# Start-up of the first QKV round: finer loading and transposing of the first x chunk, and a hand-ordered first weight piece on the tensor engine

A Trainium2 kernel in raw Bass, reviewed for correctness before it was run.

## The reference

~~~python
import jax, jax.numpy as jnp
from jax import lax
import numpy as np
D_MODEL = 2048
BATCH = 1
SEQ = 256
DEPTH = 2
N_MIXERS = 3
EPS = 1e-6
SB_HEADS = 16
SB_HEAD_DIM = D_MODEL // SB_HEADS
SB_BLOCK = 128
GM_WIDTH = D_MODEL
GM_GROUPS = 16
GM_GROUP_DIM = GM_WIDTH // GM_GROUPS
GM_CHUNK = 128
RET_HEADS = 8
RET_QK_DIM = D_MODEL // RET_HEADS
RET_V_DIM = 2 * D_MODEL // RET_HEADS
RET_CHUNK = 128
ROPE_BASE = 10000.0
D_FF = -(-8 * D_MODEL // (3 * 256)) * 256
kernel_name = "hybrid_sb_gmlp_retention_trunk"
def rmsnorm(x, g):
    xf = x.astype(jnp.float32)
    y = xf * lax.rsqrt(jnp.mean(xf * xf, axis=-1, keepdims=True) + EPS)
    return (y * g.astype(jnp.float32)).astype(x.dtype)
def layernorm(x, g):
    xf = x.astype(jnp.float32)
    mu = jnp.mean(xf, axis=-1, keepdims=True)
    xc = xf - mu
    y = xc * lax.rsqrt(jnp.mean(xc * xc, axis=-1, keepdims=True) + EPS)
    return (y * g.astype(jnp.float32)).astype(x.dtype)
def stick_breaking_mixer(h, w_qkv, w_o):
    B, S, D = h.shape
    q, k, v = jnp.split(h @ w_qkv, 3, axis=-1)
    q = q.reshape(B, S, SB_HEADS, SB_HEAD_DIM) * (SB_HEAD_DIM ** -0.5)
    k = k.reshape(B, S, SB_HEADS, SB_HEAD_DIM)
    v = v.reshape(B, S, SB_HEADS, SB_HEAD_DIM)
    nb = S // SB_BLOCK
    qb = q.reshape(B, nb, SB_BLOCK, SB_HEADS, SB_HEAD_DIM).transpose(1, 0, 3, 2, 4)
    key_pos = jnp.arange(S)
    def block(args):
        qi, i = args
        z = jnp.einsum('bhtd,bshd->bhts', qi, k, preferred_element_type=jnp.float32)
        q_pos = i * SB_BLOCK + jnp.arange(SB_BLOCK)
        causal = key_pos[None, :] < q_pos[:, None]
        log_keep = jnp.where(causal, jax.nn.log_sigmoid(-z), 0.0)
        tail = lax.cumsum(log_keep, axis=3, reverse=True) - log_keep
        a = jnp.where(causal, jnp.exp(jax.nn.log_sigmoid(z) + tail), 0.0)
        return jnp.einsum('bhts,bshd->bthd', a.astype(v.dtype), v)
    o = lax.map(block, (qb, jnp.arange(nb)))
    o = o.transpose(1, 0, 2, 3, 4).reshape(B, S, D)
    return o @ w_o
def chunked_gmlp_mixer(h, w_in, v_norm, w_s, b_s, w_o):
    B, S, D = h.shape
    u, v = jnp.split(jax.nn.gelu(h @ w_in), 2, axis=-1)
    v = layernorm(v, v_norm)
    nc = S // GM_CHUNK
    v = v.reshape(B, nc, GM_CHUNK, GM_GROUPS, GM_GROUP_DIM)
    mask = jnp.tril(jnp.ones((GM_CHUNK, GM_CHUNK), dtype=bool))
    ws = jnp.where(mask[None], w_s, 0.0).astype(v.dtype)
    mixed = jnp.einsum('gts,bcsgd->bctgd', ws, v) + b_s.T[None, None, :, :, None]
    return (u * mixed.reshape(B, S, GM_WIDTH)) @ w_o
def rotary(x, pos):
    half = x.shape[-1] // 2
    inv = ROPE_BASE ** (-jnp.linspace(0.0, 1.0, half, dtype=jnp.float32))
    ang = pos.astype(jnp.float32)[:, None] * inv[None, :]
    cos = jnp.cos(ang)[None, :, None, :]
    sin = jnp.sin(ang)[None, :, None, :]
    x1, x2 = x[..., :half], x[..., half:]
    return jnp.concatenate([x1 * cos - x2 * sin, x1 * sin + x2 * cos], axis=-1).astype(x.dtype)
def retention_mixer(h, w_qkvg, gn_gain, w_o):
    B, S, D = h.shape
    q, k, v, g = jnp.split(h @ w_qkvg, [D, 2 * D, 4 * D], axis=-1)
    pos = jnp.arange(S)
    q = rotary(q.reshape(B, S, RET_HEADS, RET_QK_DIM), pos)
    k = rotary(k.reshape(B, S, RET_HEADS, RET_QK_DIM), pos) * (RET_QK_DIM ** -0.5)
    v = v.reshape(B, S, RET_HEADS, RET_V_DIM)
    log_gamma = jnp.log(1.0 - 2.0 ** (-5.0 - jnp.arange(RET_HEADS, dtype=jnp.float32)))
    C = RET_CHUNK
    idx = jnp.arange(C, dtype=jnp.float32)
    diff = idx[:, None] - idx[None, :]
    intra_decay = jnp.where(diff[None] >= 0,
                            jnp.exp(jnp.maximum(diff, 0.0)[None] * log_gamma[:, None, None]), 0.0)
    query_decay = jnp.exp((idx + 1.0)[None, :] * log_gamma[:, None])
    key_decay = jnp.exp((C - 1.0 - idx)[None, :] * log_gamma[:, None])
    chunk_decay = jnp.exp(C * log_gamma)
    nc = S // C
    def to_chunks(t):
        return t.reshape(B, nc, C, RET_HEADS, t.shape[-1]).transpose(1, 0, 3, 2, 4).astype(jnp.float32)
    def step(state, inp):
        qc, kc, vc = inp
        scores = jnp.einsum('bhtk,bhsk->bhts', qc, kc) * intra_decay[None]
        inner = jnp.einsum('bhts,bhsv->bhtv', scores, vc)
        cross = jnp.einsum('bhtk,bhkv->bhtv', qc, state) * query_decay[None, :, :, None]
        new_state = state * chunk_decay[None, :, None, None] + jnp.einsum(
            'bhsk,bhsv->bhkv', kc * key_decay[None, :, :, None], vc)
        return new_state, inner + cross
    state0 = jnp.zeros((B, RET_HEADS, RET_QK_DIM, RET_V_DIM), jnp.float32)
    _, o = lax.scan(step, state0, (to_chunks(q), to_chunks(k), to_chunks(v)))
    o = o.transpose(1, 0, 3, 2, 4).reshape(B, S, RET_HEADS, RET_V_DIM)
    o = rmsnorm(o, gn_gain.reshape(RET_HEADS, RET_V_DIM)).reshape(B, S, 2 * D).astype(h.dtype)
    return (jax.nn.silu(g) * o) @ w_o
def swiglu_ffn(h, w_gate_up, w_down):
    gate, up = jnp.split(h @ w_gate_up, 2, axis=-1)
    return (jax.nn.silu(gate) * up) @ w_down
def setup_inputs(seed: int = 0) -> dict:
    key = jax.random.key(seed)
    ks = jax.random.split(key, 20)
    D, f32 = D_MODEL, jnp.float32
    n_sb = len(range(0, DEPTH, N_MIXERS))
    n_gm = len(range(1, DEPTH, N_MIXERS))
    n_ret = len(range(2, DEPTH, N_MIXERS))
    def w(k, shape, fan_in):
        return jax.random.normal(k, shape, f32) * (fan_in ** -0.5)
    def gain(k, shape):
        return 1.0 + 0.02 * jax.random.normal(k, shape, f32)
    return {
        "x": jax.random.normal(ks[0], (BATCH, SEQ, D), f32),
        "sb_norm": gain(ks[1], (n_sb, D)),
        "sb_w_qkv": w(ks[2], (n_sb, D, 3 * D), D),
        "sb_w_o": w(ks[3], (n_sb, D, D), D),
        "gm_norm": gain(ks[4], (n_gm, D)),
        "gm_w_in": w(ks[5], (n_gm, D, 2 * GM_WIDTH), D),
        "gm_v_norm": gain(ks[6], (n_gm, GM_WIDTH)),
        "gm_w_s": w(ks[7], (n_gm, GM_GROUPS, GM_CHUNK, GM_CHUNK), GM_CHUNK),
        "gm_b_s": 1.0 + 0.1 * jax.random.normal(ks[8], (n_gm, GM_GROUPS, GM_CHUNK), f32),
        "gm_w_o": w(ks[9], (n_gm, GM_WIDTH, D), GM_WIDTH),
        "ret_norm": gain(ks[10], (n_ret, D)),
        "ret_w_qkvg": w(ks[11], (n_ret, D, 6 * D), D),
        "ret_gn": gain(ks[12], (n_ret, 2 * D)),
        "ret_w_o": w(ks[13], (n_ret, 2 * D, D), 2 * D),
        "ffn_norm": gain(ks[14], (DEPTH, D)),
        "ffn_w_gate_up": w(ks[15], (DEPTH, D, 2 * D_FF), D),
        "ffn_w_down": w(ks[16], (DEPTH, D_FF, D), D_FF),
        "final_norm": gain(ks[17], (D,)),
    }
def reference(x, sb_norm, sb_w_qkv, sb_w_o, gm_norm, gm_w_in, gm_v_norm, gm_w_s, gm_b_s, gm_w_o,
              ret_norm, ret_w_qkvg, ret_gn, ret_w_o, ffn_norm, ffn_w_gate_up, ffn_w_down, final_norm):
    h = x
    for i in range(DEPTH):
        kind, j = i % N_MIXERS, i // N_MIXERS
        if kind == 0:
            h = h + stick_breaking_mixer(rmsnorm(h, sb_norm[j]), sb_w_qkv[j], sb_w_o[j])
        elif kind == 1:
            h = h + chunked_gmlp_mixer(rmsnorm(h, gm_norm[j]), gm_w_in[j], gm_v_norm[j],
                                       gm_w_s[j], gm_b_s[j], gm_w_o[j])
        else:
            h = h + retention_mixer(rmsnorm(h, ret_norm[j]), ret_w_qkvg[j], ret_gn[j], ret_w_o[j])
        h = h + swiglu_ffn(rmsnorm(h, ffn_norm[i]), ffn_w_gate_up[i], ffn_w_down[i])
    return rmsnorm(h, final_norm)
_drawn_inputs = setup_inputs
def setup_inputs(seed=0):
    import zlib
    import numpy as np
    out = dict(_drawn_inputs(seed))
    spreads = {}
    factors = {'sb_norm': 3.363,
     'gm_norm': 4.231,
     'gm_v_norm': 24.365,
     'ffn_norm': 3.083,
     'final_norm': 7.972,
     'gm_b_s': 2.741}
    for name, (base, spread) in spreads.items():
        noise = np.random.default_rng([zlib.crc32(name.encode()), seed]).standard_normal(out[name].shape)
        drawn = base * np.exp(spread * noise) if base else spread * noise
        out[name] = __import__('jax').numpy.asarray(drawn.astype(out[name].dtype))
    for name, factor in factors.items():
        out[name] = (out[name] * factor).astype(out[name].dtype)
    return out
~~~

## The kernel before

This version passed the check below.

Parts that the change does not touch are left out, as marked.

~~~python
import concourse.bass as bass
from concourse import mybir
from contextlib import ExitStack
def hybrid_trunk(nc, x, sb_norm, sb_w_qkv, sb_w_o, gm_norm, gm_w_in, gm_v_norm, gm_w_s, gm_b_s, gm_w_o,
                 ffn_norm, ffn_w_gate_up, ffn_w_down, final_norm, out):
    f32 = mybir.dt.float32
    f32r = mybir.dt.float32r
    bf16 = mybir.dt.bfloat16
    ALU = mybir.AluOpType
    ACT = mybir.ActivationFunctionType
    AX = mybir.AxisListType
    P = 128
    Q = 32
    S, D = x.shape
    RT = S // P
    F = ffn_w_down.shape[1]
    CH = 512
    KD = D // P
    KF = F // P
    ND = D // CH
    NF = F // CH
    TC = CH // P
    A = (D - CH) // 2
    HEADS, DH = 16, D // 16
    HG = TC
    EPS = 1e-6
    SB_SCALE = float(DH) ** -0.5
    RING = 4
    LEAD = 3
    KP = 2
    PD = KD // KP
    PF = KF // KP
    assert PD % RING == 0 and 2 * PF % RING == 0
    AT_QKV = 0
    AT_SBO = AT_QKV + 3 * ND * PD
    AT_UP = [AT_SBO + ND * PD, 0]
    AT_DOWN = [AT_UP[0] + 2 * NF * PD, 0]
    AT_GMI = AT_DOWN[0] + ND * PF
    AT_GMO = AT_GMI + 2 * ND * PD
    AT_UP[1] = AT_GMO + ND * PD
    AT_DOWN[1] = AT_UP[1] + 2 * NF * PD
    PIECES = AT_DOWN[1] + ND * PF
    LATE = PD - TC // KP
    QK_FIRST = {15: (0, (0, 1)), 16: (0, (2, 3)), 17: (0, (4, 5)), 18: (0, (6, 7)), 19: (1, (0, 1)), 20: (1, (2,)),
                21: (1, (3, 4)), 22: (1, (5, 6)), 23: (1, (7,))}
    QK_ROUND = {PD * (1 + second) + 1 + n: (second, units) for second in range(2)
                for n, units in enumerate(((0, 1), (2,), (3,), (4,), (5,), (6,), (7,)))}
    PAIR = [(c, p) for ps in (range(LATE), range(LATE, PD)) for c in range(2) for p in ps]
    FIRST = PAIR + [(2, p) for p in range(PD)]
    SBO_PAIR = [(c, p) for c in range(2) for p in range(LATE)] + [(c, p) for p in range(LATE, PD) for c in range(2)]
# ... lines 51 to 53 left out
    with ctx:
        def sb(name, shape, dt=f32):
            return ctx.enter_context(nc.sbuf_tensor(name, shape, dt))
        def sem(name):
            return ctx.enter_context(nc.semaphore(name))
# ... lines 59 to 80 left out
        used_up_to = nc.lookup_mloc(moments).addr + 32
        lead_in = sb("lead_in", [P, (nc.lookup_mloc(w_hi).addr - used_up_to) % CH // 4])
        region = sb("region", [P, 2 * KF * S])
        R0 = nc.lookup_mloc(region).addr
        assert (R0 - nc.lookup_mloc(w_hi).addr) % CH == 0
        HB = KF * S * 4
        def at(name, offset, shape, dt=f32):
            return nc.alloc_sbuf_tensor_at(name, shape, dt, offset=R0 + offset)
        hid_hi = at("hid_hi", 0, [P, KF, S], f32r)
        hid_lo = at("hid_lo", HB, [P, KF, S], f32r)
        rows_first = at("rows_first", 0, [KD, P])
        FREE = KD * S * 4
        CB = RT * CH * 4
# ... lines 94 to 98 left out
        ZW = 3 * P
        ZB = ZW * 4
# ... lines 101 to 108 left out
        vn = at("vn", HB + FREE, [P, RT, D])
        wsT = at("wsT", HB + FREE + RT * D * 4, [P, KD, P])
        ws_raw = at("ws_raw", FREE, [P, KD, P])
        u_s = at("u_s", FREE + KD * P * 4, [P, RT, CH])
        ws_cur = at("ws_cur", FREE + KD * P * 4 + CB, [P, TC, P])
        acc = ctx.enter_context(nc.psum_tensor("acc", [P, 2 * RT * CH], f32))
        tp = [ctx.enter_context(nc.psum_tensor(f"tp{i}", [P, TC * S], f32)) for i in range(2)]
        raw_loaded = [sem(f"raw_loaded{i}") for i in range(RING)]
        hi_ready, lo_ready, used = sem("hi_ready"), sem("lo_ready"), sem("used")
        consts_filled, consts_ready = sem("consts_filled"), sem("consts_ready")
        first_loaded, rows_loaded = sem("first_loaded"), sem("rows_loaded")
        rows_turned, cols_ready = sem("rows_turned"), sem("cols_ready")
        x_loaded = [sem(f"x_loaded{c}") for c in range(ND)]
        x0_rest_loaded, w0_half_loaded = sem("x0_rest_loaded"), sem("w0_half_loaded")
        half_hi, half_lo, warm_filled = sem("half_hi"), sem("half_lo"), sem("warm_filled")
        n_turned = [sem(f"n{m}_turned") for m in range(4)]
        n_hi = [sem(f"n{m}_hi") for m in range(4)]
        n_lo = [sem(f"n{m}_lo") for m in range(4)]
        n_sq = [sem(f"n{m}_sq") for m in range(5)]
        n_step, n_total, n_rstd = ({m: sem(f"n{m}_{what}") for m in (0, 1, 2, 3, 5)}
                                   for what in ("step", "total", "rstd"))
        q_out, k_out, v_out = sem("q_out"), sem("k_out"), sem("v_out")
        qk_turned, qkT_ready = sem("qk_turned"), sem("qkT_ready")
        z_ready, sig_ready = sem("z_ready"), sem("sig_ready")
        scan_ready, prod_ready, prob_ready = sem("scan_ready"), sem("prod_ready"), sem("prob_ready")
        blocks_turned, pT_turned, pT_ready = sem("blocks_turned"), sem("pT_turned"), sem("pT_ready")
# ... lines 135 to 153 left out
        def fills(base, it, per, p):
            return base // RING + it * (per // RING) + p // RING + 1
        def acc_at(chunk, rt):
            return acc[:, bass.ds(half(chunk) * (RT * CH) + rt * CH, CH)]
        def acc_both(chunk):
            return acc[:, bass.ds(half(chunk) * (RT * CH), RT * CH)].rearrange("p (r n) -> p r n", r=RT)
        def tile(t, k):
            return t[:, bass.ds(k, 1), :].rearrange("p k t -> p (k t)")
        @block.sync
        def _(sp):
            def load_x(cs, done):
                sp.dma_start(h[:, :, cs], x[:, cs].rearrange("(r p) n -> p r n", p=P)).then_inc(done, 16)
            def load(base, it, per, p, src, k0):
                if not (base == 0 and isinstance(it, int) and it == 0 and p < RING):
                    sp.wait_ge(lo_ready, base + it * per + p - RING + 1)
                sp.dma_start(raw[:, p % RING], src[:, k0:k0 + KP, :]).then_inc(raw_loaded[p % RING], 16)
            qkv = sb_w_qkv[0].rearrange("(k p) n -> p k n", p=P)
            def first_round():
                for t, (sec, p) in enumerate(FIRST):
                    src = qkv[:, :, sec * D:sec * D + CH]
                    if t == 0:
                        sp.dma_start(raw[:, 0, 0:KP // 2], src[:, 0:KP // 2, :]).then_inc(w0_half_loaded, 16)
                        load_x(slice(0, CH // 2), x_loaded[0])
                        sp.dma_start(raw[:, 0, KP // 2:KP], src[:, KP // 2:KP, :]).then_inc(raw_loaded[0], 16)
                        load_x(slice(CH // 2, CH), x0_rest_loaded)
                        continue
                    if t in (2, 3, 5):
                        c = {2: 1, 3: 2, 5: 3}[t]
                        load_x(slice(c * CH, (c + 1) * CH), x_loaded[c])
                    load(AT_QKV, 0, 3 * PD, t, src, p * KP)
            def qkv_body(j):
                for sec in range(3):
                    src = qkv[:, :, bass.ds(j * CH + sec * D, CH)]
                    for p in range(PD):
                        load(AT_QKV, j, 3 * PD, sec * PD + p, src, p * KP)
            def square(base, w, first=0):
                src = w.rearrange("(k p) n -> p k n", p=P)
                with sp.Fori(first, w.shape[1] // CH) as c:
                    for p in range(PD):
                        load(base, c, PD, p, src[:, :, bass.ds(c * CH, CH)], p * KP)
            def ffn(layer):
                up = ffn_w_gate_up[layer].rearrange("(k p) n -> p k n", p=P)
                for t, (sec, p) in enumerate(PAIR):
                    load(AT_UP[layer], 0, 2 * PD, t, up[:, :, sec * F:sec * F + CH], p * KP)
                with sp.Fori(1, NF) as i:
                    for sec in range(2):
                        src = up[:, :, bass.ds(i * CH + sec * F, CH)]
                        for p in range(PD):
                            load(AT_UP[layer], i, 2 * PD, sec * PD + p, src, p * KP)
                down = ffn_w_down[layer].rearrange("(k p) n -> p k n", p=P)
                with sp.Fori(0, ND // 2) as i:
# ... lines 205 to 217 left out
            for t, (c, p) in enumerate(PAIR):
                load(AT_GMI, 0, 2 * PD, t, w_in[:, :, c * CH + D:(c + 1) * CH + D], p * KP)
            for sec in range(2):
                with sp.Fori(2 * (1 - sec), ND) as c:
                    for p in range(PD):
# ... lines 223 to 225 left out
            o = out.rearrange("(r p) n -> p r n", p=P)
            for done, n, r, cs in ((out_r0, 1, 0, slice(0, D)), (out_dve, 1, 1, slice(0, A // 3)),
                                   (out_dve, 2, 1, slice(A // 3, A)), (out_dve, 3, 1, slice(D - CH, D))):
                sp.wait_ge(done, n)
                sp.dma_start(o[:, r, cs], h[:, r, cs]).then_inc(stored, 16)
            sp.wait_ge(stored, 16 * 5)
        @block.gpsimd
        def _(pool):
# ... lines 234 to 237 left out
            def select(t, op, fill, base, pattern, mul):
                return nc.gpsimd.affine_select(out=t, in_=t, compare_op=op, fill=fill, base=base, pattern=pattern,
                                               channel_multiplier=mul)
            select(ident[:, :], ALU.not_equal, 1.0, 0, [[-1, P]], 1).then_inc(consts_ready, 1)
# ... lines 242 to 245 left out
            for m, src in enumerate((ffn_norm[0], gm_norm[0], ffn_norm[1])):
                nc.gpsimd.dma_start(rows[m * KD:(m + 1) * KD, :],
                                    src.rearrange("(k p) -> k p", p=P)).then_inc(rows_loaded, 16)
            nc.gpsimd.dma_start(rows[3 * KD:4 * KD, :], gm_b_s[0]).then_inc(rows_loaded, 16)
            def power(m):
                pool.wait_ge(n_total[m], 1)
# ... lines 252 to 255 left out
            power(1)
            pool.wait_ge(used, AT_GMI)
            nc.gpsimd.dma_start(ws_raw[:, :, :], gm_w_s[0].rearrange("g t s -> t g s")).then_inc(ws_loaded, 16)
            power(2)
            power(5)
            pool.wait_ge(vn_ready, RT)
            nc.gpsimd.dma_start(gain_bc[:, :], final_norm[0:1, :].to_broadcast([P, D])).then_inc(fgain_loaded, 16)
            power(3)
            for r in range(RT):
                pool.wait_ge(total_r[r], 1)
                nc.gpsimd.tensor_tensor(out=rstd[:, 4, r:r + 1], in0=total[:, 4, r:r + 1],
                                        in1=minus_half[:, r:r + 1], op=ALU.pow).then_inc(rstd_r[r], 1)
        @block.scalar
        def _(act):
            act.dma_start(rows_first[:, :], sb_norm[0].rearrange("(k p) -> k p", p=P)).then_inc(first_loaded, 16)
            def split(base, it, per, p):
                act.wait_ge(raw_loaded[p % RING], 16 * fills(base, it, per, p))
                if not (base == 0 and isinstance(it, int) and it == 0 and p < RING):
                    act.wait_ge(used, base + it * per + p - RING + 1)
                nc.scalar.activation(w_hi[:, p % RING], raw[:, p % RING], ACT.Copy).then_inc(hi_ready, 1)
            def ahead(base, it, per, p):
                if not (base == AT_DOWN[1] and isinstance(it, int) and base + it * per + p + LEAD >= PIECES):
                    split(base, it, per, p + LEAD)
            def turned_gained(m, c, seen):
                act.wait_ge(n_turned[m], seen)
                for k in range(TC):
                    last = nc.scalar.activation(tile(xT_hi, c * TC + k),
                                                tp[0 if m or half(c) == 0 else 1][:, k * S:(k + 1) * S], ACT.Copy,
                                                scale=cols[:, bass.ds(c * TC + (m * KD + k), 1)])
                last.then_inc(n_hi[m], 1)
            def x_tiles_gained(ks, seen):
                act.wait_ge(n_turned[0], seen)
                for k in ks:
                    nc.scalar.activation(tile(xT_hi, k), tp[half(k // TC)][:, (k % TC) * S:(k % TC + 1) * S], ACT.Copy,
                                         scale=cols[:, k:k + 1]).then_inc(n_hi[0], 1)
            def split_half(p, n, done):
                ks = slice(n * KP // 2, (n + 1) * KP // 2)
                nc.scalar.activation(w_hi[:, p, ks], raw[:, p, ks], ACT.Copy).then_inc(done, 1)
            def squares(m, c, src):
                for r in range(RT):
# ... lines 296 to 302 left out
            def norm_chunk(which, m, c):
                carry(which, m, c)
                turned_gained(m, c, c + 1)
            def q_or_k(j, sec, dst, done, t_end):
                act.wait_ge(used, AT_QKV + j * (3 * PD) + t_end)
                if not isinstance(j, int):
                    act.wait_ge(qk_turned, j * 2 - 1 + sec)
                for r in range(RT):
                    last = nc.scalar.activation(dst[:, r], acc_at(j * 3 + sec, r), ACT.Copy, scale=rstd[:, 0, r:r + 1])
                last.then_inc(done, 1)
            def qkT_copy(g, second):
                act.wait_ge(qk_turned, g * 2 + (1 + second))
                nc.scalar.activation((kT if second else qT)[:, :, :], (k_t if second else q_t)[:, :, :],
                                     ACT.Copy).then_inc(qkT_ready, 1)
            def v_scaled(j):
                act.wait_ge(used, AT_QKV + j * (3 * PD) + 3 * PD)
                for r in range(RT):
                    last = nc.scalar.activation(v_f[:, r], acc_at(j * 3 + 2, r), ACT.Copy, scale=rstd[:, 0, r:r + 1])
                last.then_inc(v_out, 1)
            def sigmoids(g, i):
# ... lines 323 to 328 left out
            def probT_blocks(g, i, sources):
# ... lines 330 to 335 left out
                for a in sources:
                    for b in range(4):
                        ns = slice(0, 3) if a >= b else slice(1, 2)
                        last = nc.scalar.activation(dst[b * Q:(b + 1) * Q, ns, a], src[a * Q:(a + 1) * Q, ns, b], ACT.Copy)
                if 3 in sources:
# ... lines 341 to 345 left out
            def attention(g, t):
# ... lines 347 to 351 left out
                    if t == 5 + 4 * i:
                        sigmoids(g, i)
                for i in range(HG):
                    if t == 9 + 4 * i:
                        o_high(g, i)
                    if t in (6 + 4 * i, 7 + 4 * i):
                        probT_blocks(g, i, ((0, 1), (2, 3))[t - 6 - 4 * i])
            act.wait_ge(w0_half_loaded, 16)
            split_half(0, 0, half_hi)
            act.wait_ge(rows_turned, 1)
            nc.scalar.activation(cols[:, 0:KD], tp[1][:, 0:KD], ACT.Copy).then_inc(cols_ready, 1)
            act.wait_ge(cols_ready, 1)
            x_tiles_gained((0, 1), 1)
            act.wait_ge(raw_loaded[0], 16)
            split_half(0, 1, hi_ready)
            x_tiles_gained((2, 3), 2)
            act.wait_ge(raw_loaded[1], 16)
            split_half(1, 0, half_hi)
            split_half(1, 1, hi_ready)
            x_tiles_gained((4, 5), 3)
            split(AT_QKV, 0, 3 * PD, 2)
            x_tiles_gained((6, 7), 3)
            def qkv_round(j, with_attention):
                for t in range(3 * PD):
                    if not with_attention and t == 1:
                        x_tiles_gained(range(2 * TC, 3 * TC), 4)
                    ahead(AT_QKV, j, 3 * PD, t)
                    if not with_attention:
                        if t == 8:
                            x_tiles_gained(range(3 * TC, 4 * TC), 5)
                        if 3 <= t < 3 + ND:
                            c = t - 3
                            if c:
                                act.wait_ge(n_sq[0], c)
                            if c == ND - 1:
                                act.wait_ge(x_loaded[c], 16)
                            squares(0, c, h[:, :, c * CH:(c + 1) * CH])
                        if t == 6:
                            act.wait_ge(rows_turned, 2)
                            nc.scalar.activation(cols[:, KD:5 * KD], tp[0][:, 0:4 * KD],
                                                 ACT.Copy).then_inc(cols_ready, 1)
                    if t == (PD - 1 if with_attention else PD + LATE - 1):
                        if not with_attention:
                            act.wait_ge(n_rstd[0], 1)
# ... lines 396 to 400 left out
                    if with_attention:
                        attention(j - 1, t)
            qkv_round(0, False)
            with act.Fori(1, ND) as j:
                qkv_round(j, True)
            g = ND - 1
            for s in range(2 * PD):
# ... lines 408 to 419 left out
                if s == 2 * PD - 1:
                    norm_chunk(0, 1, 0)
            def residual_rest(which, m, base, first):
                with act.Fori(first, ND) as c:
                    for p in range(PD):
                        ahead(base, c, PD, p)
# ... lines 426 to 430 left out
            def gate_silu(layer, i, pieces=PD):
                act.wait_ge(used, AT_UP[layer] + pieces + i * (2 * PD))
                for r in range(RT):
                    last = nc.scalar.activation(gate[:, r], acc_at(0, r), ACT.Silu,
# ... lines 435 to 470 left out
            def gelu(c, dst, pieces=PD):
                act.wait_ge(used, AT_GMI + pieces + c * PD)
                for r in range(RT):
                    last = nc.scalar.activation(dst[r], acc_at(c, r), ACT.Gelu_apprx_tanh, scale=rstd[:, 2, r:r + 1])
# ... lines 475 to 511 left out
            def mean_squares(r, c):
                return nc.scalar.activation(junk[:, r], h[:, r, c * CH:(c + 1) * CH], ACT.Square, scale=float(D) ** -0.5,
                                            accum_out=sumsq[:, 4, r, c:c + 1])
            def final_squares(c):
# ... lines 516 to 536 left out
        def _(dve):
            def split(base, it, per, p):
                dve.wait_ge(hi_ready, base + it * per + p + 1)
                nc.vector.tensor_tensor(w_lo[:, p % RING], raw[:, p % RING], w_hi[:, p % RING].bitcast(f32),
                                        ALU.subtract).then_inc(lo_ready, 1)
            def ahead(base, it, per, p):
                if not (base == AT_DOWN[1] and isinstance(it, int) and base + it * per + p + LEAD >= PIECES):
                    split(base, it, per, p + LEAD)
            def gained_low(m, c, seen):
                dve.wait_ge(n_hi[m], seen)
                for k in range(TC):
                    last = nc.vector.scalar_tensor_tensor(
                        out=tile(xT_lo, c * TC + k), in0=tp[0 if m or half(c) == 0 else 1][:, k * S:(k + 1) * S],
                        scalar=cols[:, bass.ds(c * TC + (m * KD + k), 1)], in1=tile(xT_hi, c * TC + k).bitcast(f32),
                        op0=ALU.mult, op1=ALU.subtract)
                last.then_inc(n_lo[m], 1)
            def x_tiles_low(ks):
                for k in ks:
                    dve.wait_ge(n_hi[0], k // 2 * 2 + 2)
                    nc.vector.scalar_tensor_tensor(
                        out=tile(xT_lo, k), in0=tp[half(k // TC)][:, (k % TC) * S:(k % TC + 1) * S],
                        scalar=cols[:, k:k + 1], in1=tile(xT_hi, k).bitcast(f32), op0=ALU.mult,
                        op1=ALU.subtract).then_inc(n_lo[0], 1)
            def split_half(p, n, ready, seen, done):
                ks = slice(n * KP // 2, (n + 1) * KP // 2)
                dve.wait_ge(ready, seen)
                nc.vector.tensor_tensor(w_lo[:, p, ks], raw[:, p, ks], w_hi[:, p, ks].bitcast(f32),
                                        ALU.subtract).then_inc(done, 1)
            def turn_res(p, ready, seen, done):
                units = ((0, 1), (2,), (3,), (4,), (5,), (6, 7))[p] if p < 6 else ()
                if p == 0:
                    dve.wait_ge(ready, seen)
# ... lines 569 to 582 left out
            def add_residual(which, chunk, seen, dst):
                dve.wait_ge(used, seen)
                nc.vector.tensor_tensor(dst, acc_both(chunk), h[:, :, bass.ds(chunk * CH, CH)],
                                        ALU.add).then_inc(res_ready[which], 1)
            def turn_x(c, units):
                if 0 in units:
                    dve.wait_ge(x_loaded[c], 16)
                    dve.wait_ge(n_lo[0], TC * (c - 1))
                for n in units:
                    for b in (2 * (n % 2), 2 * (n % 2) + 1):
# ... lines 593 to 674 left out
            for s in range(2 * PD):
# ... lines 676 to 684 left out
                if s == 2 * PD - 1:
                    gained_low(1, 0, 1)
                    dve.wait_ge(n_sq[1], 1)
                    add_residual(0, 1, AT_SBO + 2 * PD, res[:, :, :])
            def residual_rest(which, m, base, first):
                with dve.Fori(first, ND) as c:
                    for p in range(PD):
# ... lines 692 to 699 left out
            def up_out(layer, i):
                dve.wait_ge(used, AT_UP[layer] + 2 * PD + i * (2 * PD))
                dve.wait_ge(gate_ready[layer], i + 1)
                for r in range(RT):
# ... lines 704 to 717 left out
            def hidden_low(layer, i):
                dve.wait_ge(f_hi[layer], i + 1)
                ks = bass.ds(i * TC, TC)
                nc.vector.tensor_tensor(hid_lo[:, ks, :], tp[1][:, :].rearrange("p (k t) -> p k t", k=TC),
                                        hid_hi[:, ks, :].bitcast(f32), ALU.subtract).then_inc(f_lo[layer], 1)
            def ffn_up(layer):
                m = 1 + 2 * layer
# ... lines 725 to 810 left out
            def y_low(c):
                dve.wait_ge(y_hi, c + 1)
                ks = bass.ds(c * TC, TC)
                nc.vector.tensor_tensor(hid_lo[:, ks, :], tp[0][:, :].rearrange("p (k t) -> p k t", k=TC),
                                        hid_hi[:, ks, :].bitcast(f32), ALU.subtract).then_inc(y_lo, 1)
            dve.wait_ge(stats_ready, ND)
            for r in range(RT):
# ... lines 818 to 888 left out
            def scaled(dst, src, r):
                return nc.vector.tensor_scalar(dst, src, rstd[:, 4, r:r + 1], None, ALU.mult)
            dve.wait_ge(part_ready, 1)
            dve.wait_ge(gained, ND - 1)
# ... lines 893 to 897 left out
            scaled(h[:, 0, last_cs], res[:, 0], 0).then_inc(out_r0, 1)
            dve.wait_ge(used, PIECES)
            last_add(1)
            last_rstd(1)
# ... lines 902 to 904 left out
            scaled(h[:, 1, last_cs], res[:, 1], 1).then_inc(out_dve, 1)
        @block.tensor
        def _(pe):
            def piece(base, it, per, p, chunk, k0, K, hi, lo, first=False):
                if first and p < 2:
                    pe.wait_ge(half_lo, p + 1)
                elif first:
                    pe.wait_ge(lo_ready, base + it * per + p + 1)
                else:
                    pe.wait_ge(hi_ready, base + it * per + p + 1)
                    for k in range(KP):
                        kt = k0 + k
                        for r in range(RT):
                            rs = slice(r * P, (r + 1) * P)
                            for part in (hi, lo):
                                nc.tensor.matmul(acc_at(chunk, r), part[:, kt, rs], w_hi[:, p % RING, k],
                                                 start=(kt == 0 and part is hi), stop=False)
                    pe.wait_ge(lo_ready, base + it * per + p + 1)
                    for k in range(KP):
                        kt = k0 + k
                        for r in range(RT):
                            last = nc.tensor.matmul(acc_at(chunk, r), hi[:, kt, r * P:(r + 1) * P],
                                                    w_lo[:, p % RING, k], start=False, stop=(kt == K - 1))
                    last.then_inc(used, 1)
                    return
                for k in range(KP):
                    kt = k0 + k
                    if first:
                        if p == 0 and k == KP // 2:
                            turn_x0(1, x0_rest_loaded)
                        if p < 2 and k == KP // 2:
                            pe.wait_ge(lo_ready, p + 1)
                        pe.wait_ge(n_lo[0], kt + 1)
                    for r in range(RT):
                        rs = slice(r * P, (r + 1) * P)
                        dst = acc_at(chunk, r)
                        nc.tensor.matmul(dst, hi[:, kt, rs], w_hi[:, p % RING, k], start=(kt == 0), stop=False)
                        nc.tensor.matmul(dst, hi[:, kt, rs], w_lo[:, p % RING, k], start=False, stop=False)
                        last = nc.tensor.matmul(dst, lo[:, kt, rs], w_hi[:, p % RING, k], start=False,
                                                stop=(kt == K - 1))
                last.then_inc(used, 1)
            def turn(dst, src):
                for k in range(TC):
                    for r in range(RT):
                        last = nc.tensor.transpose(dst[:, k * S + r * P:k * S + (r + 1) * P],
                                                   src[:, r, k * P:(k + 1) * P], ident[:, :])
                return last
            def turn_rows(dst, src, n):
                nc.tensor.transpose(dst, src[:, :], ident[0:n, 0:n]).then_inc(rows_turned, 1)
            def turn_x(c):
                pe.wait_ge(x_loaded[c], 16)
                if c == 1:
                    pe.wait_ge(cols_ready, 1)
                if c >= 2:
                    pe.wait_ge(n_lo[0], TC * (c - 1))
                turn(tp[c % 2], h[:, :, c * CH:(c + 1) * CH]).then_inc(n_turned[0], 1)
            def turn_x0(u, loaded):
                pe.wait_ge(loaded, 16)
                for k in (2 * u, 2 * u + 1):
                    for r in range(RT):
                        last = nc.tensor.transpose(tp[0][:, k * S + r * P:k * S + (r + 1) * P],
                                                   h[:, r, k * P:(k + 1) * P], ident[:, :])
                last.then_inc(n_turned[0], 1)
            def warm_up(n):
                pe.wait_ge(warm_filled, 1)
                for _ in range(n):
                    nc.tensor.matmul(acc[:, 0:CH], junk[:, 0, 0:P], junk[:, 0, :], start=True, stop=True)
            def scores(g, i):
                if i == 0:
                    pe.wait_ge(qkT_ready, g * 2 + 2)
                    pe.wait_ge(v_out, g + 1)
                else:
                    pe.wait_ge(sig_ready, g * HG + i)
                for r in range(RT):
                    keys = (r + 1) * P
                    dst = tp[0][:, r * P:r * P + keys]
                    rs = slice(r * P, (r + 1) * P)
                    last = nc.tensor.matmul(dst, qT[:, i, rs], kT[:, i, 0:keys], start=True, stop=True)
                last.then_inc(z_ready, 1)
            def turn_prob(g, i):
# ... lines 985 to 987 left out
                for b in range(3):
                    last = nc.tensor.transpose(tp[0][:, CH + b * P:CH + (b + 1) * P], prob[:, b * P:(b + 1) * P],
                                               ident[:, :])
                last.then_inc(pT_turned, 1)
            def values(g, i):
# ... lines 993 to 995 left out
                o = tp[1][:, (i % 2) * CH:(i % 2) * CH + S]
                hs = slice(i * P, (i + 1) * P)
                for n, (dst, cs) in enumerate(((o, slice(0, 2 * P)), (o[:, P:2 * P], slice(2 * P, 3 * P)))):
                    last = nc.tensor.matmul(dst, v_f[:, n, hs], probT[:, cs], start=(n == 0), stop=(n == 1))
                last.then_inc(o_ready, 1)
            def attention(g, t):
                for i in range(HG):
                    if t == 5 + 4 * i:
                        scores(g, i)
                for i in range(HG):
                    if t == 9 + 4 * i:
                        values(g, i)
            def first_round():
                for t, (sec, p) in enumerate(FIRST):
                    if sec == 2 and p == 0:
                        pe.wait_ge(q_out, 1)
                    piece(AT_QKV, 0, 3 * PD, t, sec, p * KP, KD, xT_hi, xT_lo, first=sec == 0)
                    if t < 2:
                        turn_x(1 + t)
                    if t == 5:
                        pe.wait_ge(rows_loaded, 4 * 16)
                        turn_rows(tp[0][:, 0:4 * KD], rows, 4 * KD)
            def qkv_round(j):
                for sec in range(3):
                    for p in range(PD):
                        t = sec * PD + p
                        if p == 0:
                            pe.wait_ge((k_out, v_out, q_out)[sec], j + (1 if sec == 2 else 0))
                        piece(AT_QKV, j, 3 * PD, t, j * 3 + sec, p * KP, KD, xT_hi, xT_lo)
                        attention(j - 1, t)
            warm_up(7)
            pe.wait_ge(consts_ready, 1)
            pe.wait_ge(first_loaded, 16)
            turn_rows(tp[1][:, 0:KD], rows_first, KD)
            turn_x0(0, x_loaded[0])
            warm_up(4)
            first_round()
            with pe.Fori(1, ND) as j:
                qkv_round(j)
            g = ND - 1
            pe.wait_ge(k_out, ND)
            for s, (c, p) in enumerate(SBO_PAIR):
                if p * KP >= (ND - 1) * TC and c == 0:
                    pe.wait_ge(o_lo, p * KP + KP)
                elif s == 0:
                    pe.wait_ge(o_lo, (ND - 1) * HG)
                if p == 0 and c == 1:
                    pe.wait_ge(v_out, ND)
                piece(AT_SBO, 0, 2 * PD, s, c, p * KP, KD, hid_hi, hid_lo)
                for i in range(HG):
                    if s == 6 + 2 * i:
# ... lines 1047 to 1053 left out
            turn(tp[0], res).then_inc(n_turned[1], 1)
            def residual_rest(which, base, hi, lo, first):
                with pe.Fori(first, ND) as c:
                    for p in range(PD):
                        piece(base, c, PD, p, c, p * KP, KD, hi, lo)
                    pe.wait_ge(res_ready[which], c)
            residual_rest(0, AT_SBO, hid_hi, hid_lo, 2)
            def ffn_up(layer, which):
                m = 1 + 2 * layer
                for t, (sec, p) in enumerate(PAIR):
                    if sec == 0 and p * KP % TC == 0:
                        pe.wait_ge(n_lo[m], p * KP // TC + 1)
                    if sec == 1 and p == 0:
                        pe.wait_ge(res_ready[which], ND)
                    piece(AT_UP[layer], 0, 2 * PD, t, sec, p * KP, KD, xT_hi, xT_lo)
                with pe.Fori(1, NF) as i:
                    for t in range(2 * PD):
# ... lines 1071 to 1088 left out
            for t, (c, p) in enumerate(PAIR):
                if c == 0 and p * KP % TC == 0:
                    pe.wait_ge(n_lo[2], p * KP // TC + 1)
                if c == 1 and p == 0:
                    pe.wait_ge(res_ready[1], ND)
                piece(AT_GMI, 0, 2 * PD, t, c, p * KP, KD, xT_hi, xT_lo)
            with pe.Fori(2, ND) as c:
                pe.wait_ge(gelu_ready, c - 1)
                for p in range(PD):
                    piece(AT_GMI, c, PD, p, c, p * KP, KD, xT_hi, xT_lo)
            def u_chunk(c, first):
                pe.wait_ge(gelu_ready, c + (ND - 1))
                for p in range(PD):
# ... lines 1102 to 1125 left out
            ROWWISE = 2 * PF - RING
# ... lines 1127 to 1139 left out
            for r in range(RT):
                rs = slice(r * P, (r + 1) * P)
                dst = acc_at(1, r)
                for t in range(ROWWISE, 2 * PF):
                    if r == 0:
                        pe.wait_ge(lo_ready, AT_DOWN[1] + it * (2 * PF) + t + 1)
                    for k in range(KP):
                        kt = (t - PF) * KP + k
# ... lines 1148 to 1151 left out
                    if r == RT - 1:
                        last.then_inc(used, 1)
                    elif t == 2 * PF - 1:
                        last.then_inc(first_rows, 1)
_INS = ["x", "sb_norm", "sb_w_qkv", "sb_w_o", "gm_norm", "gm_w_in", "gm_v_norm", "gm_w_s", "gm_b_s", "gm_w_o",
        "ffn_norm", "ffn_w_gate_up", "ffn_w_down", "final_norm"]
def kernel(**inputs):
# ... lines 1159 to 1164 left out
    for name in _INS:
# ... lines 1166 to 1171 left out
        args.append(nc.dram_tensor(f"in_{name}", a.shape, _mybir.dt.from_np(a.dtype), kind="ExternalInput").ap())
    rows, width = arrays["in_x"].shape
    out = nc.dram_tensor("out_0", (rows, width), _mybir.dt.float32, kind="ExternalOutput").ap()
# ... lines 1175 to 1178 left out
~~~

## The change

The change shortens the path to the first real matmul. The first 256 columns of `x` are loaded as two 128-column pieces from two queues, and tile 0 is transposed and scaled as soon as its own piece has landed. A new `first_piece` orders the products of weight piece 0 by when their operands become ready, and places the transposes of tiles 1, 2 and 3 between those products. The waits on `n_turned[0]` move up by one, the low parts of tiles 0 and 1 wait for only their own high part, and fewer warm-up matmuls are needed.

~~~diff
--- before.py
+++ after.py
@@ -118,9 +118,9 @@
         consts_filled, consts_ready = sem("consts_filled"), sem("consts_ready")
         first_loaded, rows_loaded = sem("first_loaded"), sem("rows_loaded")
         rows_turned, cols_ready = sem("rows_turned"), sem("cols_ready")
         x_loaded = [sem(f"x_loaded{c}") for c in range(ND)]
-        x0_rest_loaded, w0_half_loaded = sem("x0_rest_loaded"), sem("w0_half_loaded")
+        x0_next_loaded, x0_rest_loaded, w0_half_loaded = sem("x0_next_loaded"), sem("x0_rest_loaded"), sem("w0_half_loaded")
         half_hi, half_lo, warm_filled = sem("half_hi"), sem("half_lo"), sem("warm_filled")
         n_turned = [sem(f"n{m}_turned") for m in range(4)]
         n_hi = [sem(f"n{m}_hi") for m in range(4)]
         n_lo = [sem(f"n{m}_lo") for m in range(4)]
@@ -172,9 +172,9 @@
                 for t, (sec, p) in enumerate(FIRST):
                     src = qkv[:, :, sec * D:sec * D + CH]
                     if t == 0:
                         sp.dma_start(raw[:, 0, 0:KP // 2], src[:, 0:KP // 2, :]).then_inc(w0_half_loaded, 16)
-                        load_x(slice(0, CH // 2), x_loaded[0])
+                        load_x(slice(0, P), x_loaded[0])
                         sp.dma_start(raw[:, 0, KP // 2:KP], src[:, KP // 2:KP, :]).then_inc(raw_loaded[0], 16)
                         load_x(slice(CH // 2, CH), x0_rest_loaded)
                         continue
                     if t in (2, 3, 5):
@@ -267,8 +267,9 @@
                                         in1=minus_half[:, r:r + 1], op=ALU.pow).then_inc(rstd_r[r], 1)
         @block.scalar
         def _(act):
             act.dma_start(rows_first[:, :], sb_norm[0].rearrange("(k p) -> k p", p=P)).then_inc(first_loaded, 16)
+            act.dma_start(h[:, :, P:2 * P], x[:, P:2 * P].rearrange("(r p) n -> p r n", p=P)).then_inc(x0_next_loaded, 16)
             def split(base, it, per, p):
                 act.wait_ge(raw_loaded[p % RING], 16 * fills(base, it, per, p))
                 if not (base == 0 and isinstance(it, int) and it == 0 and p < RING):
                     act.wait_ge(used, base + it * per + p - RING + 1)
@@ -360,26 +361,27 @@
             split_half(0, 0, half_hi)
             act.wait_ge(rows_turned, 1)
             nc.scalar.activation(cols[:, 0:KD], tp[1][:, 0:KD], ACT.Copy).then_inc(cols_ready, 1)
             act.wait_ge(cols_ready, 1)
-            x_tiles_gained((0, 1), 1)
+            x_tiles_gained((0,), 1)
+            x_tiles_gained((1,), 2)
             act.wait_ge(raw_loaded[0], 16)
             split_half(0, 1, hi_ready)
-            x_tiles_gained((2, 3), 2)
+            x_tiles_gained((2, 3), 3)
             act.wait_ge(raw_loaded[1], 16)
             split_half(1, 0, half_hi)
             split_half(1, 1, hi_ready)
-            x_tiles_gained((4, 5), 3)
+            x_tiles_gained((4, 5), 4)
             split(AT_QKV, 0, 3 * PD, 2)
-            x_tiles_gained((6, 7), 3)
+            x_tiles_gained((6, 7), 4)
             def qkv_round(j, with_attention):
                 for t in range(3 * PD):
                     if not with_attention and t == 1:
-                        x_tiles_gained(range(2 * TC, 3 * TC), 4)
+                        x_tiles_gained(range(2 * TC, 3 * TC), 5)
                     ahead(AT_QKV, j, 3 * PD, t)
                     if not with_attention:
                         if t == 8:
-                            x_tiles_gained(range(3 * TC, 4 * TC), 5)
+                            x_tiles_gained(range(3 * TC, 4 * TC), 6)
                         if 3 <= t < 3 + ND:
                             c = t - 3
                             if c:
                                 act.wait_ge(n_sq[0], c)
@@ -551,9 +553,9 @@
                         op0=ALU.mult, op1=ALU.subtract)
                 last.then_inc(n_lo[m], 1)
             def x_tiles_low(ks):
                 for k in ks:
-                    dve.wait_ge(n_hi[0], k // 2 * 2 + 2)
+                    dve.wait_ge(n_hi[0], k // 2 * 2 + 2 if k >= KP else k + 1)
                     nc.vector.scalar_tensor_tensor(
                         out=tile(xT_lo, k), in0=tp[half(k // TC)][:, (k % TC) * S:(k % TC + 1) * S],
                         scalar=cols[:, k:k + 1], in1=tile(xT_hi, k).bitcast(f32), op0=ALU.mult,
                         op1=ALU.subtract).then_inc(n_lo[0], 1)
@@ -929,10 +931,8 @@
                     return
                 for k in range(KP):
                     kt = k0 + k
                     if first:
-                        if p == 0 and k == KP // 2:
-                            turn_x0(1, x0_rest_loaded)
                         if p < 2 and k == KP // 2:
                             pe.wait_ge(lo_ready, p + 1)
                         pe.wait_ge(n_lo[0], kt + 1)
                     for r in range(RT):
@@ -957,19 +957,41 @@
                     pe.wait_ge(cols_ready, 1)
                 if c >= 2:
                     pe.wait_ge(n_lo[0], TC * (c - 1))
                 turn(tp[c % 2], h[:, :, c * CH:(c + 1) * CH]).then_inc(n_turned[0], 1)
-            def turn_x0(u, loaded):
+            def turn_x0(ks, loaded):
                 pe.wait_ge(loaded, 16)
-                for k in (2 * u, 2 * u + 1):
+                for k in ks:
                     for r in range(RT):
                         last = nc.tensor.transpose(tp[0][:, k * S + r * P:k * S + (r + 1) * P],
                                                    h[:, r, k * P:(k + 1) * P], ident[:, :])
                 last.then_inc(n_turned[0], 1)
             def warm_up(n):
                 pe.wait_ge(warm_filled, 1)
                 for _ in range(n):
                     nc.tensor.matmul(acc[:, 0:CH], junk[:, 0, 0:P], junk[:, 0, :], start=True, stop=True)
+            def first_products(k, part, weight):
+                for r in range(RT):
+                    last = nc.tensor.matmul(acc_at(0, r), part[:, k, r * P:(r + 1) * P], weight[:, 0, k],
+                                            start=(k == 0 and part is xT_hi and weight is w_hi), stop=False)
+                return last
+            def first_piece():
+                pe.wait_ge(half_hi, 1)
+                pe.wait_ge(n_hi[0], 1)
+                first_products(0, xT_hi, w_hi)
+                turn_x0((1,), x0_next_loaded)
+                pe.wait_ge(half_lo, 1)
+                first_products(0, xT_hi, w_lo)
+                pe.wait_ge(n_lo[0], 1)
+                first_products(0, xT_lo, w_hi)
+                pe.wait_ge(hi_ready, 1)
+                pe.wait_ge(n_hi[0], 2)
+                first_products(1, xT_hi, w_hi)
+                turn_x0((2, 3), x0_rest_loaded)
+                pe.wait_ge(lo_ready, 1)
+                first_products(1, xT_hi, w_lo)
+                pe.wait_ge(n_lo[0], 2)
+                first_products(1, xT_lo, w_hi).then_inc(used, 1)
             def scores(g, i):
                 if i == 0:
                     pe.wait_ge(qkT_ready, g * 2 + 2)
                     pe.wait_ge(v_out, g + 1)
@@ -1008,9 +1030,12 @@
             def first_round():
                 for t, (sec, p) in enumerate(FIRST):
                     if sec == 2 and p == 0:
                         pe.wait_ge(q_out, 1)
-                    piece(AT_QKV, 0, 3 * PD, t, sec, p * KP, KD, xT_hi, xT_lo, first=sec == 0)
+                    if t == 0:
+                        first_piece()
+                    else:
+                        piece(AT_QKV, 0, 3 * PD, t, sec, p * KP, KD, xT_hi, xT_lo, first=sec == 0)
                     if t < 2:
                         turn_x(1 + t)
                     if t == 5:
                         pe.wait_ge(rows_loaded, 4 * 16)
@@ -1022,14 +1047,14 @@
                         if p == 0:
                             pe.wait_ge((k_out, v_out, q_out)[sec], j + (1 if sec == 2 else 0))
                         piece(AT_QKV, j, 3 * PD, t, j * 3 + sec, p * KP, KD, xT_hi, xT_lo)
                         attention(j - 1, t)
-            warm_up(7)
+            warm_up(6)
             pe.wait_ge(consts_ready, 1)
             pe.wait_ge(first_loaded, 16)
             turn_rows(tp[1][:, 0:KD], rows_first, KD)
-            turn_x0(0, x_loaded[0])
-            warm_up(4)
+            turn_x0((0,), x_loaded[0])
+            warm_up(1)
             first_round()
             with pe.Fori(1, ND) as j:
                 qkv_round(j)
             g = ND - 1
~~~

## The check

The check is the build for the chip, then a run in the instruction-level simulator with its race detector on. The run must end, and the outputs must be finite and agree with the reference within bounds. The ways it can end:

A. it passes
B. a data race: two accesses to the same memory (SBUF, PSUM or DRAM) that nothing orders, a PSUM bank conflict among them
C. a semaphore race: a wait that different increments can meet, or an increment or clear that is not ordered with a wait and can change what the wait sees
D. deadlock or hang: instructions wait on each other for ever, whether the build finds the cycle, the simulator stops, or the run times out
E. NaN or inf turns up in an output or on the way
F. wrong values: finite, but they differ from the reference by more than the check allows
G. a read of memory that was never written or still holds another tile's data, or an access out of bounds
H. the build refuses the kernel: no space, an operand or instruction that the hardware rules do not allow, or a check of the builder such as low-precision accumulation
I. the chip stops the program with an error

## The review, before the run

**Loads into `h`.** Columns 0:128 come from SP on `x_loaded[0]`, 128:256 from ACT on `x0_next_loaded`, and 256:512 from SP on `x0_rest_loaded`. They cover 0:512 without overlap, and each semaphore has one DMA. PE waits for 16 on each before its transposes. ACT's later `squares(0, 0, ...)` reads all 512 columns and is ordered through `n_turned[0]` at 3. Safe.

**`n_turned[0]` counts.** PE now gives 1 (tile 0), 2 (tile 1), 3 (tiles 2 and 3), 4 (chunk 1) and 5 (chunk 2). The sixth comes with chunk 3, turned on the Vector engine. ACT waits for 1, 2, 3, 4, 4, 5, 6, which matches. The order of chunk 3's increment against chunk 2's is as before.

**Deadlock.** PE reaches the tile 1 transpose after `half_hi` 1 and `n_hi[0]` 1, both of which ACT gives without needing tile 1. ACT then gives `n_hi[0]` 2 and `hi_ready` 1. DVE's low parts and `lo_ready` 1 follow. PE transposes tiles 2 and 3 before it waits for `lo_ready`, so ACT's wait for 3 is met. No cycle.

**Accumulation.** For k=0 and k=1 all three products are issued for both row tiles. `start` is set only on k=0 hi×hi, and `used` rises once. `hi_ready` 1 covers `w_hi[:, 0, 1]`. The extra `warm_up(1)` writes `acc` earlier on the same engine and is overwritten. Values and ring counts hold.

**PSUM banks of `tp[0]`: the least trusted place.** A tile is S=256 fp32, which is 1 KiB, and a bank is 2 KiB. Tiles 0 and 1 share the first bank of `tp[0]`; tiles 2 and 3 share the second.

Before the change, `turn_x0(0, ...)` wrote both tiles of the first bank before ACT read either. `dve.wait_ge(n_hi[0], k // 2 * 2 + 2)` then held DVE until ACT had finished both. The next PE write, of tiles 2 and 3, went to the other bank. Only one engine was in a bank at a time.

Now, once `n_hi[0]` is 1, two engines are released together:
- DVE passes `k + 1` = 1 and reads `tp[0][:, 0:256]` for the low part of tile 0.
- PE passes `pe.wait_ge(n_hi[0], 1)`, issues two matmuls, and runs `turn_x0((1,), x0_next_loaded)`, which writes `tp[0][:, 256:512]`.

The bytes are disjoint, but it is the same bank on all 128 partitions. PE's `pe.wait_ge(n_lo[0], 1)`, which would prove that DVE has finished tile 0, comes after the transpose. `pe.wait_ge(half_lo, 1)` is also after it, and it speaks only of the weight split. Nothing orders the two accesses.

A second unordered pair follows. ACT reads tile 1 at `n_turned[0]` 2 with no wait on `n_lo[0]`, while DVE may still be reading tile 0. The Trainium skill's page "PSUM — Partial Sum Buffer" says two engines must not be in one bank and quadrant together, even at disjoint columns and even for two reads.

The two matmuls ahead of the transpose only delay PE. By the rates on the "TensorE: Matmul & The Clock Gate" page they take about 0.43 µs warm if each is a single pass. DVE's read of 256 PSUM elements takes about 0.39 µs at `120 + FD` cycles. The margin is tiny, and a late DVE, still in its split of the first weight half, removes it.

The cure would be to hold the tile 1 transpose behind `n_lo[0]` ≥ 1, or to put tile 1 in another bank.

**Other.** `x_tiles_low` for k ≥ 2 keeps the pairwise wait. `turn_x(2)` still waits for `n_lo[0]` ≥ 4 before it reuses `tp[0]`. One more semaphore and no new SBUF make a build refusal unlikely.

Chances: A 0.20, B 0.72, C 0.02, D 0.02, E 0.005, F 0.015, G 0.01, H 0.005, I 0.005.

Forecast: B

## The result

The version failed with a data race.

~~~text
PsumBankConflict: PSUM bank conflict (core 0): PE WRITE(tp0) and the earlier DVE READ(tp0) both use PSUM bank 4, partitions 0-31, and nothing orders them: the earlier instruction is DVE instruction #3 and engine PE is only synchronized with DVE instructions through #1. Two engines may not access one 2048-byte PSUM bank within the same 32-partition quadrant at the same time, reads included and whether or not their bytes overlap (here partitions 0-127 on DVE and 0-127 on PE): the bank is one single-ported RAM per partition and the hardware does not arbitrate. On trn2 the NEFF runs to completion and NRT reports TRAINIUM_NC_ERROR_TYPE_PSUM_COLLISION (NRT_EXEC_COMPLETED_WITH_ERR, code 1004), a colliding read can return corrupted data and a colliding Activation or DVE write is mostly dropped; measured for every pairing of a PE write, an Activation read or write and a DVE read or write in one block, clean across quadrants and across banks. Order the two with a semaphore wait, or put them on different banks. (neuron-cc's scheduler fences such pairs, in a pass concourse does not run; Tile serializes the accesses to each PSUM bank.)
Prior Instruction I-3930 : DVE TensorScalarPtr wait:S[n0_hi]>=1 out=[dt.float32r@xT_set+256:[[8192, 128], [1, 256]]] in=[dt.float32@tp0_set:[[1024, 128], [1, 256]], dt.float32@cols_set:[[80, 128], [1, 1]], dt.float32@xT_set:[[8192, 128], [1, 256]]] op0=AluOpType.mult reverse0=False op1=AluOpType.subtract reverse1=False apply_transpose=False is_tensor_scalar_addr=False is_scalar_tensor_tensor=True is_tensor_tensor_scan=False negate_second_output=False  update:S[n0_lo]++1
Current Instruction I-5909 :  PE Matmult wait:S[x0_next_loaded]>=16 out=[dt.float32@tp0_set+256:[[1024, 128], [1, 128]]] in=[dt.float32@ident_set:[[128, 128], [1, 128]], dt.float32@h_set+128:[[4096, 128], [1, 128]]] start_tensor_calc=True stop_tensor_calc=True is_transpose=True tile_size=(128, 128) tile_position=(0, 0) 
~~~

## The repair

A later version passed the same check. Against the failing version:

~~~diff
--- before.py
+++ after.py
@@ -151,18 +151,20 @@
         rstd_r = [sem("rstd_r0"), sem("rstd_r1")]
         out_r0, out_act, out_dve, stored = sem("out_r0"), sem("out_act"), sem("out_dve"), sem("stored")
         block = ctx.enter_context(nc.Block())
         def fills(base, it, per, p):
             return base // RING + it * (per // RING) + p // RING + 1
         def acc_at(chunk, rt):
             return acc[:, bass.ds(half(chunk) * (RT * CH) + rt * CH, CH)]
         def acc_both(chunk):
             return acc[:, bass.ds(half(chunk) * (RT * CH), RT * CH)].rearrange("p (r n) -> p r n", r=RT)
+        def x_turned(k):
+            return acc[:, RT * CH:RT * CH + S] if k == 1 else tp[half(k // TC)][:, k % TC * S:(k % TC + 1) * S]
         def tile(t, k):
             return t[:, bass.ds(k, 1), :].rearrange("p k t -> p (k t)")
         @block.sync
         def _(sp):
             def load_x(cs, done):
                 sp.dma_start(h[:, :, cs], x[:, cs].rearrange("(r p) n -> p r n", p=P)).then_inc(done, 16)
             def load(base, it, per, p, src, k0):
                 if not (base == 0 and isinstance(it, int) and it == 0 and p < RING):
                     sp.wait_ge(lo_ready, base + it * per + p - RING + 1)
@@ -281,19 +283,19 @@
                 act.wait_ge(n_turned[m], seen)
                 for k in range(TC):
                     last = nc.scalar.activation(tile(xT_hi, c * TC + k),
                                                 tp[0 if m or half(c) == 0 else 1][:, k * S:(k + 1) * S], ACT.Copy,
                                                 scale=cols[:, bass.ds(c * TC + (m * KD + k), 1)])
                 last.then_inc(n_hi[m], 1)
             def x_tiles_gained(ks, seen):
                 act.wait_ge(n_turned[0], seen)
                 for k in ks:
-                    nc.scalar.activation(tile(xT_hi, k), tp[half(k // TC)][:, (k % TC) * S:(k % TC + 1) * S], ACT.Copy,
+                    nc.scalar.activation(tile(xT_hi, k), x_turned(k), ACT.Copy,
                                          scale=cols[:, k:k + 1]).then_inc(n_hi[0], 1)
             def split_half(p, n, done):
                 ks = slice(n * KP // 2, (n + 1) * KP // 2)
                 nc.scalar.activation(w_hi[:, p, ks], raw[:, p, ks], ACT.Copy).then_inc(done, 1)
             def squares(m, c, src):
                 for r in range(RT):
                     last = nc.scalar.activation(junk[:, r], src[:, r], ACT.Square,
                                                 accum_out=sumsq[:, m, r, bass.ds(c, 1)])
                 last.then_inc(n_sq[m], 1)
@@ -550,19 +552,19 @@
                     last = nc.vector.scalar_tensor_tensor(
                         out=tile(xT_lo, c * TC + k), in0=tp[0 if m or half(c) == 0 else 1][:, k * S:(k + 1) * S],
                         scalar=cols[:, bass.ds(c * TC + (m * KD + k), 1)], in1=tile(xT_hi, c * TC + k).bitcast(f32),
                         op0=ALU.mult, op1=ALU.subtract)
                 last.then_inc(n_lo[m], 1)
             def x_tiles_low(ks):
                 for k in ks:
                     dve.wait_ge(n_hi[0], k // 2 * 2 + 2 if k >= KP else k + 1)
                     nc.vector.scalar_tensor_tensor(
-                        out=tile(xT_lo, k), in0=tp[half(k // TC)][:, (k % TC) * S:(k % TC + 1) * S],
+                        out=tile(xT_lo, k), in0=x_turned(k),
                         scalar=cols[:, k:k + 1], in1=tile(xT_hi, k).bitcast(f32), op0=ALU.mult,
                         op1=ALU.subtract).then_inc(n_lo[0], 1)
             def split_half(p, n, ready, seen, done):
                 ks = slice(n * KP // 2, (n + 1) * KP // 2)
                 dve.wait_ge(ready, seen)
                 nc.vector.tensor_tensor(w_lo[:, p, ks], raw[:, p, ks], w_hi[:, p, ks].bitcast(f32),
                                         ALU.subtract).then_inc(done, 1)
             def turn_res(p, ready, seen, done):
                 units = ((0, 1), (2,), (3,), (4,), (5,), (6, 7))[p] if p < 6 else ()
@@ -956,19 +958,19 @@
                 if c == 1:
                     pe.wait_ge(cols_ready, 1)
                 if c >= 2:
                     pe.wait_ge(n_lo[0], TC * (c - 1))
                 turn(tp[c % 2], h[:, :, c * CH:(c + 1) * CH]).then_inc(n_turned[0], 1)
             def turn_x0(ks, loaded):
                 pe.wait_ge(loaded, 16)
                 for k in ks:
                     for r in range(RT):
-                        last = nc.tensor.transpose(tp[0][:, k * S + r * P:k * S + (r + 1) * P],
+                        last = nc.tensor.transpose(x_turned(k)[:, r * P:(r + 1) * P],
                                                    h[:, r, k * P:(k + 1) * P], ident[:, :])
                 last.then_inc(n_turned[0], 1)
             def warm_up(n):
                 pe.wait_ge(warm_filled, 1)
                 for _ in range(n):
                     nc.tensor.matmul(acc[:, 0:CH], junk[:, 0, 0:P], junk[:, 0, :], start=True, stop=True)
             def first_products(k, part, weight):
                 for r in range(RT):
                     last = nc.tensor.matmul(acc_at(0, r), part[:, k, r * P:(r + 1) * P], weight[:, 0, k],
~~~

## Which parts matter

Each of these was run through the same check:

- only the part of the repair at lines 160 to 160 (from `def tile(t, k):`) of the failing version: failed with a data race, as before
- the repair without its part at lines 290 to 290 (from `nc.scalar.activation(tile(xT_hi, k), tp[half(k // TC)][:, (k % TC) * S`) of the failing version: failed with a data race ("PsumBankConflict: PSUM bank conflict (core 0): Activation READ(tp0) and the earlier DVE READ(tp0) both use PSUM bank 4, partitions 0-31, and nothing orders them: the earlier instruction is DVE instruction #3 and engine Activation is only synchronized with DVE instructions through #1. Two engines may not access one 2048-byte PSUM bank within the same 32-partition quadrant at the same time, reads included and whether or not their bytes overlap (here partitions 0-127 on DVE and 0-127 on Activation): the bank is one single-ported RAM per partition and the ha")
- the repair without its part at lines 559 to 559 (from `out=tile(xT_lo, k), in0=tp[half(k // TC)][:, (k % TC) * S:(k % TC + 1)`) of the failing version: read memory that it had not written, or went out of bounds ("RuntimeError: Attempt to read data for psum tensor tp0 (id: 2) accessed memory that's uninitialized")
- the repair without its part at lines 965 to 965 (from `last = nc.tensor.transpose(tp[0][:, k * S + r * P:k * S + (r + 1) * P]`) of the failing version: failed with a data race, as before

## Why

**The fault.** `tp[0]` holds four turned tiles of S=256 fp32, 1 KiB each. A PSUM bank is 2 KiB per partition, so tiles 0 and 1 share one bank, which the message numbers 4. `acc` is 2048 fp32, four banks, so `tp[0]` begins at bank 4 if banks are handed out in declaration order.

In the version before the change, one `turn_x0(0, x_loaded[0])` wrote both tiles, and `dve.wait_ge(n_hi[0], k // 2 * 2 + 2)` held the Vector engine until ScalarE had finished both. The change split the transpose and loosened the wait to `k + 1`, but left both tiles in one bank.

**The order of events.**
1. ScalarE finishes tile 0 and raises `n_hi[0]` to 1.
2. That releases the Vector engine to read `tp[0][:, 0:256]` for `xT_lo` tile 0. This is the prior instruction: `wait:S[n0_hi]>=1`, input `tp0_set`, update of `n0_lo`.
3. The same value passes `pe.wait_ge(n_hi[0], 1)` in `first_piece`. PE issues its first products, then `turn_x0((1,), x0_next_loaded)`.
4. The first transpose of tile 1 writes `tp0_set+256` and reads `h_set+128`, as the message prints.

The two accesses use disjoint bytes of one bank, on the same partitions. The wait that would prove the Vector engine finished, `pe.wait_ge(n_lo[0], 1)`, stands after the transpose in PE's code. The message says PE is synchronized with the Vector engine only through its instruction #1, while the read is #3. The left-out lines keep #1 and #2 from being named with certainty.

**The second pair.** ScalarE reads tile 1 at `n_turned[0]` 2 with no wait on `n_lo[0]`, while the Vector engine may still be reading tile 0. The run that kept ScalarE on `tp[0]` failed on exactly this: Activation READ against DVE READ in bank 4.

**The repair.** `x_turned(k)` sends tile 1 to `acc[:, RT * CH:RT * CH + S]`, columns 1024 to 1279, the third bank of `acc`. All other tiles keep their old place. PE's write, ScalarE's read and the Vector engine's read of tile 1 then all miss tile 0's bank. The accesses are physically apart, so this cures the fault and does not merely silence the check.

The borrowed bank is idle at that time. `warm_up` writes `acc[:, 0:CH]`, and `first_products` uses chunk 0, the first two banks. Chunk 1 first appears in `FIRST` at t=6, since LATE is 8 − 2 = 6. `first_piece` has by then waited for `n_lo[0]` 2, so both readers of tile 1 are done, and the `start` at k=0 overwrites what is left there.

**Which parts are needed.** All of them. The definition alone fails as before, since nothing uses it. Without the PE part the write still goes to `tp0` and the race is as before. Without the ScalarE part the read pair appears. Without the Vector part the engine reads `tp0` where nothing was written, and the simulator stops on uninitialized memory.

**Not settled.** Holding the tile 1 transpose behind `n_lo[0]` ≥ 1 should also order both pairs, at the cost of the overlap; it was not run. How often the accesses would meet in time is not shown.

## On a chip

Yes, whenever the two accesses overlap in time. The skill's PSUM page states that any two of TensorE, ScalarE and VectorE in one bank and quadrant raise a collision error even at disjoint columns, with colliding reads mostly returning wrong data. That could corrupt `xT_lo` tile 0 here, or that or tile 1's high part in the ScalarE pair; whether the timing makes them meet was not measured.

## The review in hindsight

The review was right. The deciding step was to turn the tile size into banks ("1 KiB, and a bank is 2 KiB") and then ask what one value of `n_hi[0]` releases. It named the two instructions the tool later printed, saw that `pe.wait_ge(n_lo[0], 1)` comes after the transpose, and did not let disjoint bytes settle the matter. It also named the ScalarE and Vector read pair, which a run of parts later confirmed, and listed another bank for tile 1 as a cure, which is the repair used.

Two small flaws. It calls `warm_up(1)` "extra", though it replaces `warm_up(4)`. The timing of 0.43 µs against 0.39 µs was not needed: the check asks for an ordering, and the review had already shown there was none.

## What to carry to other kernels

When a batched step is split so that its parts overlap, count PSUM ownership in 2 KiB banks and not in tiles. Parts that shared a bank safely under one coarse wait need separate banks, separate 32-partition quadrants, or a wait on every other engine still in the bank, readers against readers included. When a wait threshold is loosened, list every engine that the new value releases and the bank each touches next. When a buffer is moved to another bank, move its writer and all its readers together, and check when the borrowed bank is next used.
